# A change to a kernel

A Trainium2 kernel in Tile for eight cores. Each change is traced through the code before it is run; then its result is given, and at the end why.

## The inputs

From the reference program:

~~~python
D_MODEL = 1024
BATCH = 1
SEQ = 512
DEPTH = 1
D_MIX = D_MODEL
D_A = D_MIX // 2
A_GROUPS = 4
A_DH = D_A // A_GROUPS
A_CHUNK = 128
D_B = D_MIX - D_A
B_HEADS = 8
B_DH = D_B // B_HEADS
B_BLOCK = 256
B_TOPK = 3
B_QCHUNK = 64
D_IN_PROJ = 2 * D_A + 3 * D_B
D_PLE = 256
N_GROUPS = 4
EXP_PER_GROUP = 8
N_EXPERTS = N_GROUPS * EXP_PER_GROUP
D_FF_EXP = 256
TOP_K_EXP = 2
MOE_TCHUNK = 2048
EPS = 1e-6
NEG = -1e30
kernel_name = "hymba_gmlp_moba_hiermoe_block"
_drawn_inputs = setup_float32
def setup_float32(seed: int = 0) -> dict:
    key = jax.random.key(0)
    ks = jax.random.split(key, 24)
    f = jnp.float32
    nrm = lambda k, shape, s: jax.random.normal(k, shape, f) * s
    gain = lambda k, shape: 1.0 + 0.05 * jax.random.normal(k, shape, f)
    L = DEPTH
    return {
        "x": jax.random.normal(ks[0], (BATCH, SEQ, D_MODEL), f),
        "p": jax.random.normal(ks[1], (DEPTH, BATCH, SEQ, D_PLE), f),
        "g_mix": gain(ks[2], (L, D_MODEL)),
        "w_in": nrm(ks[3], (L, D_MODEL, D_IN_PROJ), D_MODEL ** -0.5),
        "g_v_a": gain(ks[4], (L, D_A)),
        "w_s": nrm(ks[5], (L, A_GROUPS, A_CHUNK, A_CHUNK), A_CHUNK ** -0.5),
        "b_s": 1.0 + 0.1 * jax.random.normal(ks[6], (L, A_GROUPS, A_CHUNK), f),
        "g_q": gain(ks[7], (L, B_DH)),
        "g_k": gain(ks[8], (L, B_DH)),
        "g_out_a": gain(ks[9], (L, D_A)),
        "g_out_b": gain(ks[10], (L, D_B)),
        "w_out": nrm(ks[11], (L, D_MIX, D_MODEL), D_MIX ** -0.5),
        "g_ffn": gain(ks[12], (L, D_MODEL)),
        "w_group": nrm(ks[13], (L, D_MODEL, N_GROUPS), D_MODEL ** -0.5),
        "w_expert": nrm(ks[14], (L, D_MODEL, N_EXPERTS), D_MODEL ** -0.5),
        "w_gate_e": nrm(ks[15], (L, N_EXPERTS, D_MODEL, D_FF_EXP), D_MODEL ** -0.5),
        "w_up_e": nrm(ks[16], (L, N_EXPERTS, D_MODEL, D_FF_EXP), D_MODEL ** -0.5),
        "w_down_e": nrm(ks[17], (L, N_EXPERTS, D_FF_EXP, D_MODEL), D_FF_EXP ** -0.5),
        "g_ple": gain(ks[18], (L, D_MODEL)),
        "w_ple": nrm(ks[19], (L, D_PLE, D_MODEL), D_PLE ** -0.5),
        "w_ple_gate": nrm(ks[20], (L, D_MODEL, D_MODEL), D_MODEL ** -0.5),
    }
def setup_float32(seed=0):
    import zlib
    import numpy as np
    out = dict(_drawn_inputs(seed))
    spreads = {}
    factors = {'g_ple': 8.0}
    for name, (base, spread) in spreads.items():
        noise = np.random.default_rng([zlib.crc32(name.encode()), seed]).standard_normal(out[name].shape)
        drawn = base * np.exp(spread * noise) if base else spread * noise
        out[name] = __import__('jax').numpy.asarray(drawn.astype(out[name].dtype))
    for name, factor in factors.items():
        out[name] = (out[name] * factor).astype(out[name].dtype)
    return out
def setup_inputs():
    return {k: jnp.asarray(v).astype(jnp.bfloat16) for k, v in setup_float32(0).items()}
~~~

## The kernel

This version passes the check below. Lines that stand in the diff are not repeated here, as marked.

~~~python
import concourse.bass as bass
from concourse import mybir
from concourse.masks import make_identity
BF = mybir.dt.bfloat16
F32 = mybir.dt.float32
U32 = mybir.dt.uint32
AF = mybir.ActivationFunctionType
ALU = mybir.AluOpType
AX = mybir.AxisListType.X
ALL = ("core_a", "core_b", "hbm")
GRP = ("core_a", "core_b")
RG = [list(range(8))]
EPS = 1e-6
NEG = -1e30
def input_shard_spec():
    return {
        "p": (None, None, ALL, None),
        "g_v_a": (None, ALL),
        "w_s": (None, GRP, None, None),
        "b_s": (None, GRP, None),
        "w_gate_e": (None, ALL, None, None),
        "w_up_e": (None, ALL, None, None),
        "w_down_e": (None, ALL, None, None),
    }
def kernel(tc, ins, outs):
    nc = tc.nc
# ... lines 27 to 75 stand in the diff
        iota1 = st([128, 128], BF, "iota1")
# ... lines 77 to 133 stand in the diff
        rsv = st([128, 4], F32, "rsv")
        lnv = st([128, 4], F32, "lnv")
        A.activation(lnv[:], ssv[:], AF.Ln, bias=epst[:, 0:1], scale=1.0 / 128)
# ... lines 137 to 305 stand in the diff
        pTs = st([128, 2, 64], BF, "pTs")
        V.tensor_copy(pTs[:].rearrange("p k t -> p (k t)"), tpp[:, 0:128])
        pp = pm("pp")
        for m in range(8):
            for k in range(2):
# ... lines 311 to 321 stand in the diff
        for j in range(3):
# ... lines 323 to 337 stand in the diff
                    mm = hh * 4 + m
                    for j in range(4):
                        T.matmul(g[:, m * 128:(m + 1) * 128], lhsT=hx[:, j, mm * 128:(mm + 1) * 128], rhs=P[:, e, j], start=j == 0, stop=j == 3)
                if hh:
# ... lines 342 to 423 stand in the diff
~~~

## The check

Each version is built for the chip and then run in the instruction-level simulator with its race detector on. The run must end, and the outputs must be finite and agree with the reference within bounds. A version can fail by a data race, a semaphore race, a deadlock, NaN or inf, wrong values, a read of memory that it has not written, or a refusal by the build. The simulator fills memory that was never written with NaN and refuses most reads of bytes that still belong to an earlier tile. Tile gives a tile its slot at its first write; tiles of one tag take their slots in the order in which the code first writes them, while other ready work may be reordered; a deadlock over slots is found when the kernel is built.

## Change 1, to the kernel above

~~~diff
--- before.py
+++ after.py
@@ -27,49 +27,58 @@
     V, A, G, T, S = nc.vector, nc.scalar, nc.gpsimd, nc.tensor, nc.sync
     pid = S.partition_id()
     pidv = V.partition_id()
-    with tc.sbuf_pool(name="sb", bufs=1) as sb, tc.psum_pool(name="ps", bufs=1) as ps:
-        def st(shape, dt, name):
-            return sb.tile(shape, dt, name=name)
+    vhalf = (pidv % 2) * 64
+    eoff = pidv * 4
+    order = tc.manual_schedule(engines={mybir.EngineType.PE, mybir.EngineType.Activation})
+    with tc.sbuf_pool(name="sb", bufs=1) as sb, tc.psum_pool(name="ps", bufs=1) as ps, order:
+        def st(shape, dt, name, tag=None, bufs=1):
+            if tag is None:
+                return sb.tile(shape, dt, name=name)
+            return sb.tile(shape, dt, name=name, tag=tag, bufs=bufs)
         def pt(name):
             return ps.tile([128, 1024], BF, name=name, tag="t", bufs=2)
         def pm(name):
             return ps.tile([128, 512], F32, name=name, tag="m", bufs=6)
-        x_sb = sb.tile([128, 4, 1024], BF, name="x_sb", tag="x8")
+        g_raw = st([8, 128], BF, "g_raw")
+        A.dma_start(out=g_raw[:], in_=ins["g_mix"][0].rearrange("(k p) -> k p", p=128))
+        x_sb = st([128, 4, 1024], BF, "x_sb", "x8")
         xv = ins["x"][0].rearrange("(n p) d -> p n d", p=128)
         for j in range(4):
-            S.dma_start(out=x_sb[:, j], in_=xv[:, j])
-        w = st([128, 8, 6, 64], BF, "w")
+            A.dma_start(out=x_sb[:, j], in_=xv[:, j])
+        w = st([128, 8, 384], BF, "w")
         W = ins["w_in"][0].rearrange("(k p) c -> p k c", p=128)
         own = pid * 64
-        par = (pid + 1 - 2 * (pid % 2)) * 64
-        for i, off in enumerate((own, 512 + own, 512 + par, 1024 + own, 1536 + own, 2048 + own)):
-            S.dma_start(out=w[:, :, i], in_=W[:, :, bass.ds(off, 64)])
-        g_raw = st([40, 128], BF, "g_raw")
-        V.memset(g_raw[:], 0.0)
-        G.dma_start(out=g_raw[0:8], in_=ins["g_mix"][0].rearrange("(k p) -> k p", p=128))
-        G.dma_start(out=g_raw[32:33, 0:64], in_=ins["g_q"][0:1])
-        G.dma_start(out=g_raw[33:34, 0:64], in_=ins["g_k"][0:1])
-        G.dma_start(out=g_raw[34:35], in_=ins["b_s"][0])
-        ws_raw = st([128, 128], BF, "ws_raw")
-        G.dma_start(out=ws_raw[:], in_=ins["w_s"][0, 0])
-        gv_b = st([128, 64], BF, "gv_b")
-        G.dma_start(out=gv_b[:], in_=ins["g_v_a"][0:1].to_broadcast([128, 64]))
-        G.dma_start(out=g_raw[8:16], in_=ins["g_ffn"][0].rearrange("(k p) -> k p", p=128))
-        G.dma_start(out=g_raw[16:24], in_=ins["g_ple"][0].rearrange("(k p) -> k p", p=128))
-        G.dma_start(out=g_raw[24:32, 0:64], in_=ins["g_out_a"][0].rearrange("(k p) -> k p", p=64))
-        G.dma_start(out=g_raw[24:32, 64:128], in_=ins["g_out_b"][0].rearrange("(k p) -> k p", p=64))
+        S.dma_start(out=w[:, :, 0:64], in_=W[:, :, bass.ds(own, 64)])
+        S.dma_start(out=w[:, :, 64:192], in_=W[:, :, bass.ds(512 + (pid // 2) * 128, 128)])
+        for i in range(3):
+            S.dma_start(out=w[:, :, 192 + i * 64:256 + i * 64], in_=W[:, :, bass.ds(1024 + 512 * i + own, 64)])
         idn = st([128, 128], BF, "idn")
         make_identity(nc, idn[:])
+        r_raw = st([32, 128], BF, "r_raw")
+        V.memset(r_raw[:], 0.0)
+        ws_raw = st([128, 128], BF, "ws_raw")
+        gv_b = st([128, 64], BF, "gv_b")
+        G.dma_start(out=r_raw[24:25, 0:64], in_=ins["g_q"][0:1])
+        G.dma_start(out=r_raw[25:26, 0:64], in_=ins["g_k"][0:1])
+        G.dma_start(out=r_raw[26:27], in_=ins["b_s"][0])
+        G.dma_start(out=ws_raw[:], in_=ins["w_s"][0, 0])
+        G.dma_start(out=gv_b[:], in_=ins["g_v_a"][0:1].to_broadcast([128, 64]))
         cmask = st([128, 128], BF, "cmask")
         V.memset(cmask[:], 0.0)
         G.affine_select(out=cmask[:], in_=cmask[:], compare_op=ALU.is_ge, fill=NEG, base=0,
                         pattern=[[-1, 128]], channel_multiplier=1)
+        G.dma_start(out=r_raw[0:8], in_=ins["g_ffn"][0].rearrange("(k p) -> k p", p=128))
+        G.dma_start(out=r_raw[8:16], in_=ins["g_ple"][0].rearrange("(k p) -> k p", p=128))
+        G.dma_start(out=r_raw[16:24, 0:64], in_=ins["g_out_a"][0].rearrange("(k p) -> k p", p=64))
+        G.dma_start(out=r_raw[16:24, 64:128], in_=ins["g_out_b"][0].rearrange("(k p) -> k p", p=64))
+        epst = st([128, 1], F32, "epst")
+        V.memset(epst[:], EPS)
+        ones = st([128, 128], BF, "ones")
+        V.memset(ones[:], 1.0)
         hones = st([128, 128], BF, "hones")
         V.memset(hones[:], 0.0)
         V.memset(hones[0:64, 0:64], 1.0)
         V.memset(hones[64:128, 64:128], 1.0)
-        ones = st([128, 128], BF, "ones")
-        V.memset(ones[:], 1.0)
         ltri = st([128, 128], BF, "ltri")
         G.affine_select(out=ltri[:], in_=ones[:], compare_op=ALU.is_gt, fill=0.0, base=0,
                         pattern=[[1, 128]], channel_multiplier=-1)
@@ -77,57 +86,84 @@
         G.iota(iota1[:], pattern=[[1, 128]], base=1, channel_multiplier=0, allow_small_or_imprecise_dtypes=True)
         iota32 = st([64, 32], F32, "iota32")
         G.iota(iota32[:], pattern=[[1, 32]], base=0, channel_multiplier=0, allow_small_or_imprecise_dtypes=True)
-        epst = st([128, 1], F32, "epst")
-        V.memset(epst[:], EPS)
-        def rsqrt_mean(out, in_, n):
-            tmp = st(list(out.shape), F32, "rs_tmp")
-            A.activation(tmp[:], in_, AF.Ln, bias=epst[0:out.shape[0], 0:1], scale=1.0 / n)
-            A.activation(out, tmp[:], AF.Exp, scale=-0.5)
-        xT = st([128, 8, 512], BF, "xT")
+        xo_raw = st([64, 1024], BF, "xo_raw")
+        S.dma_start(out=xo_raw[:], in_=ins["x"][0, bass.ds(own, 64)])
+        wo = st([128, 8, 1024], BF, "wo")
+        S.dma_start(out=wo[0:64], in_=ins["w_out"][0, 0:512].rearrange("(r p) d -> p r d", p=64))
+        S.dma_start(out=wo[64:128], in_=ins["w_out"][0, 512:1024].rearrange("(r p) d -> p r d", p=64))
+        wr = st([128, 8, 36], BF, "wr")
+        S.dma_start(out=wr[:, :, 0:32], in_=ins["w_expert"][0].rearrange("(k p) e -> p k e", p=128))
+        S.dma_start(out=wr[:, :, 32:36], in_=ins["w_group"][0].rearrange("(k p) e -> p k e", p=128))
+        p_sb = st([64, 256], BF, "p_sb")
+        S.dma_start(out=p_sb[:], in_=ins["p"][0, 0])
+        wp = st([128, 2, 1024], BF, "wp")
+        S.dma_start(out=wp[:], in_=ins["w_ple"][0].rearrange("(k p) d -> p k d", p=128))
+        wg = st([128, 4, 8, 256], BF, "wg")
+        wu = st([128, 4, 8, 256], BF, "wu")
+        wd = st([128, 4, 2, 1024], BF, "wd")
+        for e in range(4):
+            S.dma_start(out=wg[:, e], in_=ins["w_gate_e"][0, e].rearrange("(k p) f -> p k f", p=128))
+            S.dma_start(out=wu[:, e], in_=ins["w_up_e"][0, e].rearrange("(k p) f -> p k f", p=128))
+            S.dma_start(out=wd[:, e], in_=ins["w_down_e"][0, e].rearrange("(k p) f -> p k f", p=128))
+        wpg = st([128, 8, 1024], BF, "wpg")
+        for h in range(2):
+            S.dma_start(out=wpg[:, 4 * h:4 * h + 4], in_=ins["w_ple_gate"][0, 512 * h:512 * h + 512].rearrange("(k p) d -> p k d", p=128))
+        A.preload_act_table_set("natural_log_exp_and_others")
+        t = pt("gt")
+        T.transpose(t[:, 0:8], g_raw[:], idn[0:8, 0:8])
+        gmx = st([128, 8], F32, "gmx")
+        V.tensor_copy(gmx[:], t[:, 0:8])
+        xT = st([128, 8, 512], BF, "xT", "xT8")
         junk = st([128, 1024], BF, "junk")
         ssx = st([128, 4], F32, "ssx")
-        A.preload_act_table_set("natural_log_exp_and_others")
         for j in range(4):
             t = pt("xt")
             for k in range(8):
                 T.transpose(t[:, k * 128:(k + 1) * 128], x_sb[:, j, k * 128:(k + 1) * 128], idn[:])
-            V.tensor_copy(xT[:, :, j * 128:(j + 1) * 128], t[:].rearrange("p (k q) -> p k q", k=8))
+            V.tensor_tensor(xT[:, :, j * 128:(j + 1) * 128], t[:].rearrange("p (k q) -> p k q", k=8),
+                            gmx[:].unsqueeze(2).to_broadcast([128, 8, 128]), op=ALU.mult)
             A.activation(junk[:], x_sb[:, j], AF.Square, accum_out=ssx[:, j:j + 1])
         rsx = st([128, 4], F32, "rsx")
-        rsqrt_mean(rsx[:], ssx[:], 1024)
-        t = pt("gt")
-        T.transpose(t[:, 0:40], g_raw[:], idn[0:40, 0:40])
-        gT = st([128, 40], F32, "gT")
-        V.tensor_copy(gT[:], t[:, 0:40])
+        lnx = st([128, 4], F32, "lnx")
+        A.activation(lnx[:], ssx[:], AF.Ln, bias=epst[:, 0:1], scale=1.0 / 1024)
+        A.activation(rsx[:], lnx[:], AF.Exp, scale=-0.5)
+        A.preload_act_table(AF.Gelu_apprx_tanh)
+        ga = st([128, 4, 192], BF, "ga")
+        qkv = st([128, 4, 3, 64], BF, "qkv")
+        for i in range(4):
+            a = pm("pa")
+            for k in range(8):
+                T.matmul(a[:, 0:192], lhsT=xT[:, k, i * 128:(i + 1) * 128], rhs=w[:, k, 0:192], start=k == 0, stop=k == 7)
+            A.activation(ga[:, i], a[:, 0:192], AF.Gelu_apprx_tanh, scale=rsx[:, i:i + 1])
+        A.preload_act_table_set("natural_log_exp_and_others")
+        ssqk = st([128, 4, 2], F32, "ssqk")
+        for i in range(4):
+            a = pm("pb")
+            for k in range(8):
+                T.matmul(a[:, 0:192], lhsT=xT[:, k, i * 128:(i + 1) * 128], rhs=w[:, k, 192:384], start=k == 0, stop=k == 7)
+            for q in range(2):
+                A.activation(junk[:, 0:64], a[:, 64 * q:64 * q + 64], AF.Square, scale=rsx[:, i:i + 1], accum_out=ssqk[:, i, q:q + 1])
+            V.tensor_scalar(qkv[:, i].rearrange("p a b -> p (a b)"), a[:, 0:192], rsx[:, i:i + 1], None, op0=ALU.mult)
+        lnq = st([128, 8], F32, "lnq")
+        rsqk = st([128, 4, 2], F32, "rsqk")
+        A.activation(lnq[:], ssqk[:].rearrange("p i a -> p (i a)"), AF.Ln, bias=epst[:, 0:1], scale=1.0 / 64)
+        A.activation(rsqk[:].rearrange("p i a -> p (i a)"), lnq[:], AF.Exp, scale=-0.5)
+        qn = st([128, 4, 2, 64], BF, "qn")
+        V.tensor_tensor(qn[:], qkv[:, :, 0:2], rsqk[:].unsqueeze(3).to_broadcast([128, 4, 2, 64]), op=ALU.mult)
+        t = pt("gt2")
+        T.transpose(t[:, 0:32], r_raw[:], idn[0:32, 0:32])
+        gT = st([128, 32], F32, "gT")
+        V.tensor_copy(gT[:], t[:, 0:32])
         gqk = st([64, 1], F32, "gqk")
-        V.scalar_tensor_tensor(out=gqk[:], in0=gT[0:64, 32:33], scalar=0.125, in1=gT[0:64, 33:34], op0=ALU.mult, op1=ALU.mult)
+        V.scalar_tensor_tensor(out=gqk[:], in0=gT[0:64, 24:25], scalar=0.125, in1=gT[0:64, 25:26], op0=ALU.mult, op1=ALU.mult)
         wst = st([128, 128], BF, "wst")
         G.affine_select(out=ws_raw[:], in_=ws_raw[:], compare_op=ALU.is_ge, fill=0.0, base=0,
                         pattern=[[-1, 128]], channel_multiplier=1)
         t = pt("wt")
         T.transpose(t[:, 0:128], ws_raw[:], idn[:])
         V.tensor_copy(wst[:], t[:, 0:128])
-        xo = st([128, 8, 64], BF, "xo")
-        V.tensor_copy(xo[:], xT[:, :, bass.ds(pidv * 64, 64)])
-        for g in range(2):
-            for k in range(8):
-                V.tensor_scalar(w[:, k, 3 * g:3 * g + 3], w[:, k, 3 * g:3 * g + 3], gT[:, k:k + 1], None, op0=ALU.mult)
-        ga = st([128, 4, 3, 64], BF, "ga")
-        qkv = st([128, 4, 3, 64], BF, "qkv")
-        for i in range(4):
-            a = pm("pa")
-            for k in range(8):
-                T.matmul(a[:, 0:192], lhsT=xT[:, k, i * 128:(i + 1) * 128], rhs=w[:, k, 0:3].rearrange("p a b -> p (a b)"), start=k == 0, stop=k == 7)
-            A.activation(ga[:, i].rearrange("p a b -> p (a b)"), a[:, 0:192], AF.Gelu_apprx_tanh, scale=rsx[:, i:i + 1])
-        A.preload_act_table_set("natural_log_exp_and_others")
-        for i in range(4):
-            a = pm("pb")
-            for k in range(8):
-                T.matmul(a[:, 0:192], lhsT=xT[:, k, i * 128:(i + 1) * 128], rhs=w[:, k, 3:6].rearrange("p a b -> p (a b)"), start=k == 0, stop=k == 7)
-            V.tensor_scalar(qkv[:, i].rearrange("p a b -> p (a b)"), a[:, 0:192], rsx[:, i:i + 1], None, op0=ALU.mult)
-        ycat = st([128, 4, 2, 64], BF, "ycat")
+        gav = ga[:, :, 64:192]
         sqv = st([128, 4, 128], BF, "sqv")
-        gav = ga[:, :, 1:3].rearrange("p i a b -> p i (a b)")
         V.tensor_tensor(sqv[:], gav, gav, op=ALU.mult)
         ssv = st([128, 4], F32, "ssv")
         V.reduce_sum(ssv[:], sqv[:], axis=AX)
@@ -137,169 +173,85 @@
         A.activation(rsv[:], lnv[:], AF.Exp, scale=-0.5)
         vn = st([128, 4, 64], BF, "vn")
         for i in range(4):
-            V.scalar_tensor_tensor(out=vn[:, i], in0=ga[:, i, 1], scalar=rsv[:, i:i + 1], in1=gv_b[:], op0=ALU.mult, op1=ALU.mult)
-        mx = pm("mx")
-        T.matmul(mx[:, 0:256], lhsT=wst[:], rhs=vn[:].rearrange("p i b -> p (i b)"), start=True, stop=True)
-        V.scalar_tensor_tensor(out=ycat[:, :, 0], in0=mx[:, 0:256].rearrange("p (i b) -> p i b", i=4), scalar=gT[:, 34:35], in1=ga[:, :, 0], op0=ALU.add, op1=ALU.mult)
-        sqk = st([128, 4, 2, 64], BF, "sqk")
-        V.tensor_tensor(sqk[:], qkv[:, :, 0:2], qkv[:, :, 0:2], op=ALU.mult)
-        ssqk = st([128, 8], F32, "ssqk")
-        V.reduce_sum(ssqk[:], sqk[:].rearrange("p i a b -> p (i a) b"), axis=AX)
-        lnq = st([128, 8], F32, "lnq")
-        rsqk = st([128, 4, 2], F32, "rsqk")
-        A.activation(lnq[:], ssqk[:], AF.Ln, bias=epst[:, 0:1], scale=1.0 / 64)
-        A.activation(rsqk[:].rearrange("p i a -> p (i a)"), lnq[:], AF.Exp, scale=-0.5)
-        qn = st([128, 4, 2, 64], BF, "qn")
-        V.tensor_tensor(qn[:], qkv[:, :, 0:2], rsqk[:].unsqueeze(3).to_broadcast([128, 4, 2, 64]), op=ALU.mult)
+            V.scalar_tensor_tensor(out=vn[:, i], in0=ga[:, i, bass.ds(64 + vhalf, 64)], scalar=rsv[:, i:i + 1], in1=gv_b[:], op0=ALU.mult, op1=ALU.mult)
         tq = pt("tq")
-        for i in range(4):
-            for a in range(2):
+        for a in range(2):
+            for i in range(4):
                 T.transpose(tq[0:64, a * 512 + i * 128:a * 512 + (i + 1) * 128], qn[:, i, a], idn[:])
         qkT = st([64, 2, 512], BF, "qkT")
+        V.tensor_scalar(qkT[:, 0], tq[0:64, 0:512], gqk[:, 0:1], None, op0=ALU.mult)
         A.activation(qkT[:, 1], tq[0:64, 512:1024], AF.Copy)
-        V.tensor_scalar(qkT[:, 0], tq[0:64, 0:512], gqk[:, 0:1], None, op0=ALU.mult)
         nmx = st([128, 4], F32, "nmx")
         rsum = st([128, 4], F32, "rsum")
         rinv = st([128, 4], F32, "rinv")
+        sc = {}
+        pr = {}
         for i in (3, 2, 1, 0):
             n = (i + 1) * 128
-            s = pm("sc")
+            s = sc[i] = pm("sc")
             T.matmul(s[:, 0:n], lhsT=qkT[:, 0, i * 128:n], rhs=qkT[:, 1, 0:n], start=True, stop=False)
             T.matmul(s[:, i * 128:n], lhsT=idn[:], rhs=cmask[:], start=False, stop=True)
             V.tensor_reduce(nmx[:, i:i + 1], s[:, 0:n], axis=AX, op=ALU.max, negate=True)
-            pr = sb.tile([128, 512], BF, name="pr", tag="pr", bufs=2)
-            A.activation(pr[:, 0:n], s[:, 0:n], AF.Exp, bias=nmx[:, i:i + 1], accum_out=rsum[:, i:i + 1])
-            tp = pt("tp")
+            pr[i] = st([128, n], BF, "pr%d" % i)
+            A.activation(pr[i][:], s[:, 0:n], AF.Exp, bias=nmx[:, i:i + 1], accum_out=rsum[:, i:i + 1])
+            V.reciprocal(rinv[:, i:i + 1], rsum[:, i:i + 1])
+            V.tensor_scalar(pr[i][:], pr[i][:], rinv[:, i:i + 1], None, op0=ALU.mult)
+        mx = pm("mx")
+        T.matmul(mx[:, 0:256], lhsT=wst[:], rhs=vn[:].rearrange("p i b -> p (i b)"), start=True, stop=True)
+        ya = st([128, 4, 64], BF, "ya")
+        V.scalar_tensor_tensor(out=ya[:], in0=mx[:, 0:256].rearrange("p (i b) -> p i b", i=4), scalar=gT[:, 26:27], in1=ga[:, :, 0:64], op0=ALU.add, op1=ALU.mult)
+        yT = st([128, 512], BF, "yT")
+        o = pm("o")
+        prT = st([128, 4, 512], BF, "prT")
+        def pv(i):
             for b in range(i + 1):
-                T.transpose(tp[:, b * 128:(b + 1) * 128], pr[:, b * 128:(b + 1) * 128], idn[:])
-            prT = sb.tile([128, 512], BF, name="prT", tag="prT", bufs=2)
-            V.tensor_copy(prT[:, 0:n], tp[:, 0:n])
-            o = pm("o")
+                T.matmul(o[64:128, i * 128:(i + 1) * 128], lhsT=qkv[:, b, 2], rhs=prT[:, i, b * 128:(b + 1) * 128], start=b == 0, stop=b == i)
+        tp = pt("tp")
+        for i in (3, 2):
             for b in range(i + 1):
-                T.matmul(o[:, 0:64], lhsT=prT[:, b * 128:(b + 1) * 128], rhs=qkv[:, b, 2], start=b == 0, stop=b == i)
-            V.reciprocal(rinv[:, i:i + 1], rsum[:, i:i + 1])
-            V.tensor_scalar(ycat[:, i, 1], o[:, 0:64], rinv[:, i:i + 1], None, op0=ALU.mult)
+                T.transpose(tp[:, (3 - i) * 512 + b * 128:(3 - i) * 512 + (b + 1) * 128], pr[i][:, b * 128:(b + 1) * 128], idn[:])
+            n = (i + 1) * 128
+            if i == 3:
+                V.tensor_copy(prT[:, i, 0:n], tp[:, 0:n])
+            else:
+                A.activation(prT[:, i, 0:n], tp[:, 512:512 + n], AF.Copy)
         ty = pt("ty")
         for i in range(4):
-            T.transpose(ty[:, i * 128:(i + 1) * 128], ycat[:, i].rearrange("p a b -> p (a b)"), idn[:])
-        yT = st([128, 512], BF, "yT")
-        V.tensor_copy(yT[:], ty[:, 0:512])
+            T.transpose(ty[0:64, i * 128:(i + 1) * 128], ya[:, i], idn[:])
+        A.activation(yT[0:64], ty[0:64, 0:512], AF.Copy)
+        pv(3)
+        tp = pt("tp1")
+        for i in (1, 0):
+            for b in range(i + 1):
+                T.transpose(tp[:, (1 - i) * 256 + b * 128:(1 - i) * 256 + (b + 1) * 128], pr[i][:, b * 128:(b + 1) * 128], idn[:])
+        V.tensor_copy(prT[:, 1, 0:256], tp[:, 0:256])
+        V.tensor_copy(prT[:, 0, 0:128], tp[:, 256:384])
+        pv(2)
+        pv(1)
+        pv(0)
+        V.tensor_copy(yT[64:128], o[64:128])
         yr = st([128, 8, 64], BF, "yr")
         with tc.collective(replica_groups=RG, shared_outs=[yr[:]], sems=1) as cc:
             (rv,) = cc.sems
             inc = cc.remote_dma_broadcast_einops(yr[:], yT[:], remote_sem=rv, rearrange="R p (S t) -> S p R t")
             cc.wait_inc(rv, inc, acquire=[yr[:]])
-        wo = st([128, 8, 1024], BF, "wo")
-        S.dma_start(out=wo[0:64], in_=ins["w_out"][0, 0:512].rearrange("(r p) d -> p r d", p=64))
-        S.dma_start(out=wo[64:128], in_=ins["w_out"][0, 512:1024].rearrange("(r p) d -> p r d", p=64))
-        wr = st([128, 8, 36], BF, "wr")
-        S.dma_start(out=wr[:, :, 0:32], in_=ins["w_expert"][0].rearrange("(k p) e -> p k e", p=128))
-        S.dma_start(out=wr[:, :, 32:36], in_=ins["w_group"][0].rearrange("(k p) e -> p k e", p=128))
-        wg = st([128, 4, 8, 256], BF, "wg")
-        wu = st([128, 4, 8, 256], BF, "wu")
-        wd = st([128, 4, 2, 1024], BF, "wd")
-        for e in range(4):
-            S.dma_start(out=wg[:, e], in_=ins["w_gate_e"][0, e].rearrange("(k p) f -> p k f", p=128))
-            S.dma_start(out=wu[:, e], in_=ins["w_up_e"][0, e].rearrange("(k p) f -> p k f", p=128))
-            S.dma_start(out=wd[:, e], in_=ins["w_down_e"][0, e].rearrange("(k p) f -> p k f", p=128))
-        p_sb = st([64, 256], BF, "p_sb")
-        S.dma_start(out=p_sb[:], in_=ins["p"][0, 0])
-        wp = st([128, 2, 1024], BF, "wp")
-        S.dma_start(out=wp[:], in_=ins["w_ple"][0].rearrange("(k p) d -> p k d", p=128))
-        wpg = st([128, 8, 1024], BF, "wpg")
-        for h in range(2):
-            S.dma_start(out=wpg[:, 4 * h:4 * h + 4], in_=ins["w_ple_gate"][0, 512 * h:512 * h + 512].rearrange("(k p) d -> p k d", p=128))
-        def colsum_rsqrt(sq, lhs, n, name):
-            s = pm("cs")
-            for k in range(8):
-                T.matmul(s[:, 0:64], lhsT=lhs[:], rhs=sq[:, k], start=k == 0, stop=k == 7)
+        def bk(g):
+            return g.unsqueeze(2).to_broadcast([128, 8, 64])
+        def bt(r):
+            return r.unsqueeze(1).to_broadcast([128, 8, 64])
+        def colsum_rsqrt(s, n, name):
             ln = st([128, 64], F32, name + "l")
             rs = st([128, 64], F32, name + "r")
             A.activation(ln[:], s[:, 0:64], AF.Ln, bias=epst[:, 0:1], scale=1.0 / n)
             A.activation(rs[:], ln[:], AF.Exp, scale=-0.5)
             return rs
-        def bk(g):
-            return g.unsqueeze(2).to_broadcast([128, 8, 64])
-        def bt(r):
-            return r.unsqueeze(1).to_broadcast([128, 8, 64])
-        ysq = st([128, 8, 64], BF, "ysq")
-        V.tensor_tensor(ysq[:], yr[:], yr[:], op=ALU.mult)
-        rsy = colsum_rsqrt(ysq, hones, 512, "rsy")
-        yg = st([128, 8, 64], F32, "yg")
-        V.tensor_tensor(yg[:], yr[:], bk(gT[:, 24:32]), op=ALU.mult)
-        yn = st([128, 8, 64], BF, "yn")
-        V.tensor_tensor(yn[:], yg[:], bt(rsy[:]), op=ALU.mult)
-        ph = pm("ph")
-        for m in range(8):
-            for r in range(8):
-                T.matmul(ph[:, m * 64:(m + 1) * 64], lhsT=wo[:, r, m * 128:(m + 1) * 128], rhs=yn[:, r], start=r == 0, stop=r == 7)
-        h = st([128, 8, 64], F32, "h")
-        V.tensor_tensor(h[:], ph[:].rearrange("p (m t) -> p m t", m=8), xo[:], op=ALU.add)
-        hsq = st([128, 8, 64], BF, "hsq")
-        A.activation(hsq[:], h[:], AF.Square)
-        rsh = colsum_rsqrt(hsq, ones, 1024, "rsh")
-        hg = st([128, 8, 64], F32, "hg")
-        V.tensor_tensor(hg[:], h[:], bk(gT[:, 8:16]), op=ALU.mult)
-        hn = st([128, 8, 64], BF, "hn")
-        V.tensor_tensor(hn[:], hg[:], bt(rsh[:]), op=ALU.mult)
-        th = pt("th")
+        t = pt("xot")
         for k in range(8):
-            T.transpose(th[0:64, k * 128:(k + 1) * 128], hn[:, k], idn[:])
-        snd = st([64, 1024], BF, "snd")
-        V.tensor_copy(snd[:], th[0:64])
-        hx = st([128, 4, 1024], BF, "hx")
-        with tc.collective(replica_groups=RG, shared_outs=[hx[:]], sems=1) as cc:
-            (rv,) = cc.sems
-            inc = cc.remote_dma_broadcast_einops(hx[:], snd[:], remote_sem=rv, repeat="R (j p) f -> S (R p) j f", sizes={"j": 4})
-            cc.wait_inc(rv, inc, acquire=[hx[:]])
-        pl = pm("pl")
-        for k in range(8):
-            T.matmul(pl[0:64, 0:36], lhsT=hn[:, k], rhs=wr[:, k], start=k == 0, stop=k == 7)
-        lg = st([64, 40], F32, "lg")
-        V.memset(lg[:], NEG)
-        V.tensor_copy(lg[:, 0:36], pl[0:64, 0:36])
-        gm = st([64, 8], F32, "gm")
-        gi = st([64, 8], U32, "gi")
-        V.max(gm[:], lg[:, 32:40])
-        V.max_index(gi[:], gm[:], lg[:, 32:40])
-        ngm = st([64, 1], F32, "ngm")
-        V.tensor_scalar(ngm[:], gm[:, 0:1], -1.0, None, op0=ALU.mult)
-        gex = st([64, 4], F32, "gex")
-        gsum = st([64, 1], F32, "gsum")
-        A.activation(gex[:], lg[:, 32:36], AF.Exp, bias=ngm[:, 0:1], accum_out=gsum[:])
-        gif = st([64, 1], F32, "gif")
-        V.tensor_copy(gif[:], gi[:, 0:1])
-        pen = st([64, 4], F32, "pen")
-        V.tensor_scalar(pen[:], iota32[:, 0:4], gif[:, 0:1], NEG, op0=ALU.not_equal, op1=ALU.mult)
-        em = st([64, 4, 8], F32, "em")
-        V.tensor_tensor(em[:], lg[:, 0:32].rearrange("p (g e) -> p g e", g=4), pen[:].unsqueeze(2).to_broadcast([64, 4, 8]), op=ALU.add)
-        e8 = st([64, 8], F32, "e8")
-        ei = st([64, 8], U32, "ei")
-        emf = em[:].rearrange("p g e -> p (g e)")
-        V.max(e8[:], emf)
-        V.max_index(ei[:], e8[:], emf)
-        eif = st([64, 2], F32, "eif")
-        V.tensor_copy(eif[:], ei[:, 0:2])
-        dl = st([64, 1], F32, "dl")
-        V.tensor_tensor(dl[:], e8[:, 1:2], e8[:, 0:1], op=ALU.subtract)
-        ex = st([64, 1], F32, "ex")
-        A.activation(ex[:], dl[:], AF.Exp)
-        den = st([64, 1], F32, "den")
-        V.scalar_tensor_tensor(out=den[:], in0=ex[:], scalar=1.0, in1=gsum[:], op0=ALU.add, op1=ALU.mult)
-        cw = st([64, 2], F32, "cw")
-        V.reciprocal(cw[:, 0:1], den[:])
-        V.tensor_tensor(cw[:, 1:2], cw[:, 0:1], ex[:], op=ALU.mult)
-        c1 = st([64, 32], F32, "c1")
-        c2 = st([64, 32], F32, "c2")
-        cmb = st([64, 32], BF, "cmb")
-        V.tensor_scalar(c1[:], iota32[:], eif[:, 0:1], cw[:, 0:1], op0=ALU.is_equal, op1=ALU.mult)
-        V.tensor_scalar(c2[:], iota32[:], eif[:, 1:2], cw[:, 1:2], op0=ALU.is_equal, op1=ALU.mult)
-        V.tensor_tensor(cmb[:], c1[:], c2[:], op=ALU.add)
-        cx = st([128, 4, 32], BF, "cx")
-        with tc.collective(replica_groups=RG, shared_outs=[cx[:]], sems=1) as cc:
-            (rv,) = cc.sems
-            inc = cc.remote_dma_broadcast_einops(cx[:], cmb[:], remote_sem=rv, repeat="R (j p) f -> S (R p) j f", sizes={"j": 4})
-            cc.wait_inc(rv, inc, acquire=[cx[:]])
+            T.transpose(t[:, k * 64:(k + 1) * 64], xo_raw[:, k * 128:(k + 1) * 128], idn[0:64, 0:64])
+        xo = st([128, 8, 64], BF, "xo")
+        V.tensor_copy(xo[:].rearrange("p k t -> p (k t)"), t[:, 0:512])
+        for r in range(8):
+            V.tensor_scalar(wo[:, r], wo[:, r], gT[:, 16 + r:17 + r], None, op0=ALU.mult)
         tpp = pt("tpp")
         for k in range(2):
             T.transpose(tpp[:, k * 64:(k + 1) * 64], p_sb[:, k * 128:(k + 1) * 128], idn[0:64, 0:64])
@@ -311,11 +263,102 @@
                 T.matmul(pp[:, m * 64:(m + 1) * 64], lhsT=wp[:, k, m * 128:(m + 1) * 128], rhs=pTs[:, k], start=k == 0, stop=k == 1)
         ple = st([128, 8, 64], BF, "ple")
         A.activation(ple[:].rearrange("p m t -> p (m t)"), pp[:], AF.Copy)
+        wrf = st([128, 8, 36], F32, "wrf")
+        V.tensor_copy(wrf[:], wr[:])
+        ysq = st([128, 8, 64], BF, "ysq", "sq")
+        V.tensor_tensor(ysq[:], yr[:], yr[:], op=ALU.mult)
+        s = pm("cs")
+        for k in range(8):
+            T.matmul(s[:, 0:64], lhsT=hones[:], rhs=ysq[:, k], start=k == 0, stop=k == 7)
+        rsy = colsum_rsqrt(s, 512, "rsy")
+        yn = st([128, 8, 64], BF, "yn")
+        V.tensor_tensor(yn[:], yr[:], bt(rsy[:]), op=ALU.mult)
+        ph = pm("ph")
+        for m in range(8):
+            for r in range(8):
+                T.matmul(ph[:, m * 64:(m + 1) * 64], lhsT=wo[:, r, m * 128:(m + 1) * 128], rhs=yn[:, r], start=r == 0, stop=r == 7)
+        h = st([128, 8, 64], F32, "h")
+        V.tensor_tensor(h[:], ph[:].rearrange("p (m t) -> p m t", m=8), xo[:], op=ALU.add)
+        hg = st([128, 8, 64], BF, "hg")
+        V.tensor_tensor(hg[:], h[:], bk(gT[:, 0:8]), op=ALU.mult)
+        hsq = st([128, 8, 64], BF, "hsq", "sq")
+        A.activation(hsq[:], h[:], AF.Square)
+        th = pt("th")
+        for k in range(8):
+            T.transpose(th[0:64, k * 128:(k + 1) * 128], hg[:, k], idn[:])
+        snd = st([64, 1024], BF, "snd")
+        V.tensor_copy(snd[:], th[0:64])
+        hx = st([128, 4, 1024], BF, "hx")
+        with tc.collective(replica_groups=RG, shared_outs=[hx[:]], sems=1) as cc:
+            (rv,) = cc.sems
+            inc = cc.remote_dma_broadcast_einops(hx[:], snd[:], remote_sem=rv, repeat="R (j p) f -> S (R p) j f", sizes={"j": 4})
+            cc.wait_inc(rv, inc, acquire=[hx[:]])
+        hgf = st([128, 8, 64], F32, "hgf")
+        V.tensor_tensor(hgf[:], h[:], bk(gT[:, 0:8]), op=ALU.mult)
+        ph2 = pm("hs")
+        for k in range(8):
+            T.matmul(ph2[0:64, 0:1], lhsT=hsq[:, k], rhs=ones[:, 0:1], start=k == 0, stop=k == 7)
+        lnh = st([64, 1], F32, "lnh")
+        rsh = st([64, 1], F32, "rsh")
+        A.activation(lnh[:], ph2[0:64, 0:1], AF.Ln, bias=epst[0:64, 0:1], scale=1.0 / 1024)
+        A.activation(rsh[:], lnh[:], AF.Exp, scale=-0.5)
+        pl = pm("pl")
+        for k in range(8):
+            T.matmul(pl[0:64, 0:36], lhsT=hgf[:, k], rhs=wrf[:, k], start=k == 0, stop=k == 7)
+        lg = st([64, 40], F32, "lg")
+        V.memset(lg[:], NEG)
+        V.tensor_scalar(lg[:, 0:36], pl[0:64, 0:36], rsh[:, 0:1], None, op0=ALU.mult)
+        gm = st([64, 8], F32, "gm")
+        gi = st([64, 8], U32, "gi")
+        V.max(gm[:], lg[:, 32:40])
+        ngm = st([64, 1], F32, "ngm")
+        V.tensor_scalar(ngm[:], gm[:, 0:1], -1.0, None, op0=ALU.mult)
+        gex = st([64, 4], F32, "gex")
+        gsum = st([64, 1], F32, "gsum")
+        A.activation(gex[:], lg[:, 32:36], AF.Exp, bias=ngm[:, 0:1], accum_out=gsum[:])
+        V.max_index(gi[:], gm[:], lg[:, 32:40])
+        gif = st([64, 1], F32, "gif")
+        V.tensor_copy(gif[:], gi[:, 0:1])
+        pen = st([64, 4], F32, "pen")
+        V.tensor_scalar(pen[:], iota32[:, 0:4], gif[:, 0:1], NEG, op0=ALU.not_equal, op1=ALU.mult)
+        em = st([64, 4, 8], F32, "em")
+        V.tensor_tensor(em[:], lg[:, 0:32].rearrange("p (g e) -> p g e", g=4), pen[:].unsqueeze(2).to_broadcast([64, 4, 8]), op=ALU.add)
+        e8 = st([64, 8], F32, "e8")
+        ei = st([64, 8], U32, "ei")
+        emf = em[:].rearrange("p g e -> p (g e)")
+        V.max(e8[:], emf)
+        dl = st([64, 1], F32, "dl")
+        V.tensor_tensor(dl[:], e8[:, 1:2], e8[:, 0:1], op=ALU.subtract)
+        ex = st([64, 1], F32, "ex")
+        A.activation(ex[:], dl[:], AF.Exp)
         A.preload_act_table(AF.Silu)
-        co = st([128, 4, 4], BF, "co")
-        V.tensor_copy(co[:], cx[:, :, bass.ds(pidv * 4, 4)])
+        V.max_index(ei[:], e8[:], emf)
+        eif = st([64, 2], F32, "eif")
+        V.tensor_copy(eif[:], ei[:, 0:2])
+        den = st([64, 1], F32, "den")
+        V.scalar_tensor_tensor(out=den[:], in0=ex[:], scalar=1.0, in1=gsum[:], op0=ALU.add, op1=ALU.mult)
+        cw = st([64, 2], F32, "cw")
+        V.reciprocal(cw[:, 0:1], den[:])
+        V.tensor_tensor(cw[:, 1:2], cw[:, 0:1], ex[:], op=ALU.mult)
+        c1 = st([64, 32], F32, "c1")
+        c2 = st([64, 32], F32, "c2")
+        cmb = st([64, 33], BF, "cmb")
+        V.tensor_copy(cmb[:, 32:33], rsh[:])
+        V.tensor_scalar(c1[:], iota32[:], eif[:, 0:1], cw[:, 0:1], op0=ALU.is_equal, op1=ALU.mult)
+        V.tensor_scalar(c2[:], iota32[:], eif[:, 1:2], cw[:, 1:2], op0=ALU.is_equal, op1=ALU.mult)
+        V.tensor_tensor(cmb[:, 0:32], c1[:], c2[:], op=ALU.add)
+        cx = st([128, 4, 33], BF, "cx")
+        with tc.collective(replica_groups=RG, shared_outs=[cx[:]], sems=1) as cc:
+            (rv,) = cc.sems
+            inc = cc.remote_dma_broadcast_einops(cx[:], cmb[:], remote_sem=rv, repeat="R (j p) f -> S (R p) j f", sizes={"j": 4})
+            cc.wait_inc(rv, inc, acquire=[cx[:]])
+        macc = st([128, 8, 512], BF, "macc", "xT8")
+        G.memset(macc[:], 0.0)
+        co = st([128, 4, 5], F32, "co")
+        V.tensor_copy(co[:, :, 0:4], cx[:, :, bass.ds(eoff, 4)])
+        V.tensor_copy(co[:, :, 4:5], cx[:, :, 32:33])
         mk = st([128, 4, 4], BF, "mk")
-        V.tensor_scalar(mk[:], co[:], 0.0, None, op0=ALU.is_gt)
+        V.tensor_scalar(mk[:], co[:, :, 0:4], 0.0, None, op0=ALU.is_gt)
         pk = pm("pk")
         pkv = pk[:, 0:16].rearrange("p (j e) -> p j e", j=4)
         T.matmul(pk[:, 0:16], lhsT=ltri[:], rhs=mk[:].rearrange("p j e -> p (j e)"), start=True, stop=False)
@@ -323,15 +366,19 @@
             T.matmul(pkv[:, j + 1:4], lhsT=ones[:], rhs=mk[:, j:j + 1].to_broadcast([128, 3 - j, 4]), start=False, stop=j == 2)
         rk = st([128, 16], F32, "rk")
         V.scalar_tensor_tensor(out=rk[:], in0=pk[:, 0:16], scalar=1.0, in1=mk[:].rearrange("p j e -> p (j e)"), op0=ALU.add, op1=ALU.mult)
+        pn = pm("pn")
+        for j in range(4):
+            T.matmul(pn[:, 0:4], lhsT=ones[:], rhs=mk[:, j], start=j == 0, stop=j == 3)
         P = st([128, 4, 4, 128], BF, "P")
-        for e in range(4):
+        Q = st([128, 4, 4, 128], BF, "Q")
+        def onehots(e):
             for j in range(4):
-                V.tensor_scalar(P[:, e, j], iota1[:], rk[:, j * 4 + e:j * 4 + e + 1], None, op0=ALU.is_equal)
-        Sc = st([128, 4, 512], BF, "Sc")
-        cs = st([128, 4], F32, "cs")
-        ye = st([128, 4, 1024], BF, "ye")
-        for e in range(4):
-            xe = sb.tile([128, 8, 128], BF, name="xe", tag="xe", bufs=2)
+                V.tensor_scalar(P[:, e, j], iota1[:], rk[:, j * 4 + e:j * 4 + e + 1], co[:, j, 4:5], op0=ALU.is_equal, op1=ALU.mult)
+        def onehots_c(e):
+            for j in range(4):
+                V.tensor_scalar(Q[:, e, j], iota1[:], rk[:, j * 4 + e:j * 4 + e + 1], co[:, j, e:e + 1], op0=ALU.is_equal, op1=ALU.mult)
+        def gather(e):
+            xe = st([128, 8, 128], BF, "xe", "xe", 2)
             for hh in range(2):
                 g = pm("g")
                 for m in range(4):
@@ -342,82 +389,115 @@
                     A.activation(xe[:, 4:8].rearrange("p m s -> p (m s)"), g[:], AF.Copy)
                 else:
                     V.tensor_copy(xe[:, 0:4].rearrange("p m s -> p (m s)"), g[:])
-            pc = pm("pc")
-            for j in range(4):
-                T.matmul(pc[:, 0:1], lhsT=P[:, e, j], rhs=co[:, j, e:e + 1], start=j == 0, stop=j == 3)
-            V.tensor_copy(cs[:, e:e + 1], pc[:, 0:1])
+            return xe
+        def scat(e, out):
             tsc = pt("tsc")
             for j in range(4):
-                T.transpose(tsc[:, j * 128:(j + 1) * 128], P[:, e, j], idn[:])
-            V.tensor_copy(Sc[:, e].rearrange("p (R j q) -> p j R q", R=8, j=4), tsc[:, 0:512].rearrange("p (j R q) -> p j R q", j=4, R=8))
+                T.transpose(tsc[:, j * 128:(j + 1) * 128], Q[:, e, j], idn[:])
+            V.tensor_copy(out.rearrange("p (R j q) -> p j R q", R=8, j=4), tsc[:, 0:512].rearrange("p (j R q) -> p j R q", j=4, R=8))
+        def gate_up(e, xe):
             gu = pm("gu")
             for m, wt in enumerate((wg, wg, wu, wu)):
                 f = (m % 2) * 128
                 for k in range(8):
                     T.matmul(gu[:, m * 128:(m + 1) * 128], lhsT=wt[:, e, k, f:f + 128], rhs=xe[:, k], start=k == 0, stop=k == 7)
-            sl = sb.tile([128, 256], BF, name="sl", tag="sl", bufs=2)
+            sl = st([128, 256], BF, "sl", "sl", 2)
             A.activation(sl[:], gu[:, 0:256], AF.Silu)
-            aT = sb.tile([128, 2, 128], BF, name="aT", tag="aT", bufs=2)
+            aT = st([128, 2, 128], BF, "aT", "aT", 2)
             V.tensor_tensor(aT[:].rearrange("p f s -> p (f s)"), gu[:, 256:512], sl[:], op=ALU.mult)
+            return aT
+        def down(e, aT, out):
             for hh in range(2):
                 d = pm("d")
                 for f in range(2):
                     T.matmul(d[:], lhsT=aT[:, f], rhs=wd[:, e, f, hh * 512:(hh + 1) * 512], start=f == 0, stop=f == 1)
                 if hh:
-                    A.activation(ye[:, e, 512:1024], d[:], AF.Copy, scale=cs[:, e:e + 1])
+                    A.activation(out[:, 512:1024], d[:], AF.Copy)
                 else:
-                    V.tensor_scalar(ye[:, e, 0:512], d[:], cs[:, e:e + 1], None, op0=ALU.mult)
+                    V.tensor_copy(out[:, 0:512], d[:])
+        Sc = st([128, 4, 512], BF, "Sc")
+        ye = st([128, 4, 1024], BF, "ye")
+        xe, aT = {}, {}
+        onehots(0)
+        onehots(1)
+        xe[0] = gather(0)
+        onehots_c(0)
+        onehots(2)
+        xe[1] = gather(1)
+        scat(0, Sc[:, 0])
+        onehots_c(1)
+        onehots(3)
+        aT[0] = gate_up(0, xe[0])
+        xe[2] = gather(2)
+        scat(1, Sc[:, 1])
+        onehots_c(2)
+        aT[1] = gate_up(1, xe[1])
+        down(0, aT[0], ye[:, 0])
+        xe[3] = gather(3)
+        scat(2, Sc[:, 2])
+        onehots_c(3)
+        aT[2] = gate_up(2, xe[2])
+        down(1, aT[1], ye[:, 1])
+        scat(3, Sc[:, 3])
+        aT[3] = gate_up(3, xe[3])
+        down(2, aT[2], ye[:, 2])
+        down(3, aT[3], ye[:, 3])
         A.preload_act_table_set("natural_log_exp_and_others")
         rec = st([128, 2, 8, 256], BF, "rec")
-        h2 = st([128, 8, 64], F32, "h2")
         for hh in range(2):
-            mo = sb.tile([128, 8, 4, 64], BF, name="mo", tag="mo", bufs=2)
+            mo = st([128, 8, 4, 64], BF, "mo", "mo", 2)
             for m in range(4):
                 mm = hh * 4 + m
                 q = pm("q")
                 for e in range(4):
                     T.matmul(q[:], lhsT=ye[:, e, mm * 128:(mm + 1) * 128], rhs=Sc[:, e], start=e == 0, stop=e == 3)
-                qv = q[:].rearrange("p (S t) -> p S t", S=8)
-                if m % 2:
-                    A.activation(mo[:, :, m], qv, AF.Copy)
-                else:
-                    V.tensor_copy(mo[:, :, m], qv)
+                V.tensor_tensor(mo[:, :, m], q[:].rearrange("p (S t) -> p S t", S=8), macc[:, mm].rearrange("p (S t) -> p S t", S=8), op=ALU.add)
             with tc.collective(replica_groups=RG, shared_outs=[rec[:, hh]], sems=1) as cc:
                 (rv,) = cc.sems
                 inc = cc.remote_dma_broadcast_einops(rec[:, hh], mo[:].rearrange("p S m t -> p S (m t)"), remote_sem=rv, rearrange="R p S f -> S p R f")
                 cc.wait_inc(rv, inc, acquire=[rec[:, hh]])
+        h2 = st([128, 8, 64], F32, "h2")
+        qsq = st([128, 8, 64], BF, "qsq", "sq")
+        hp = st([128, 8, 64], BF, "hp")
+        s = pm("cs")
+        pg = [pm("pga"), pm("pgb")]
+        for hh in range(2):
+            m4 = slice(4 * hh, 4 * hh + 4)
             pr2 = pm("pr2")
             for r in range(8):
                 T.matmul(pr2[:, 0:256], lhsT=idn[:], rhs=rec[:, hh, r], start=r == 0, stop=r == 7)
-            V.tensor_tensor(h2[:, 4 * hh:4 * hh + 4].rearrange("p m t -> p (m t)"), pr2[:, 0:256], h[:, 4 * hh:4 * hh + 4].rearrange("p m t -> p (m t)"), op=ALU.add)
-        qsq = st([128, 8, 64], BF, "qsq")
-        A.activation(qsq[:], h2[:], AF.Square)
-        hp = st([128, 8, 64], BF, "hp")
-        V.tensor_tensor(hp[:], h2[:], bk(gT[:, 16:24]), op=ALU.mult)
-        rsp = colsum_rsqrt(qsq, ones, 1024, "rsp")
-        pg = pm("pg")
-        for m in range(8):
-            for k in range(8):
-                T.matmul(pg[:, m * 64:(m + 1) * 64], lhsT=wpg[:, k, m * 128:(m + 1) * 128], rhs=hp[:, k], start=k == 0, stop=k == 7)
+            V.tensor_tensor(h2[:, m4], pr2[:, 0:256].rearrange("p (m t) -> p m t", m=4), h[:, m4], op=ALU.add)
+            A.activation(qsq[:, m4], h2[:, m4], AF.Square)
+            V.tensor_tensor(hp[:, m4], h2[:, m4], gT[:, 8 + 4 * hh:12 + 4 * hh].unsqueeze(2).to_broadcast([128, 4, 64]), op=ALU.mult)
+            for k in range(4 * hh, 4 * hh + 4):
+                T.matmul(s[:, 0:64], lhsT=ones[:], rhs=qsq[:, k], start=k == 0, stop=k == 7)
+            for m in range(8):
+                for k in range(4 * hh, 4 * hh + 4):
+                    T.matmul(pg[hh][:, m * 64:(m + 1) * 64], lhsT=wpg[:, k, m * 128:(m + 1) * 128], rhs=hp[:, k], start=k % 4 == 0, stop=k % 4 == 3)
+        rsp = colsum_rsqrt(s, 1024, "rsp")
         A.preload_act_table(AF.Sigmoid)
+        zl = st([128, 8, 64], F32, "zl")
+        V.tensor_copy(zl[:].rearrange("p m t -> p (m t)"), pg[0][:])
         z = st([128, 8, 64], F32, "z")
-        V.tensor_tensor(z[:], pg[:].rearrange("p (m t) -> p m t", m=8), bt(rsp[:]), op=ALU.mult)
         sg = st([128, 8, 64], BF, "sg")
-        A.activation(sg[:], z[:], AF.Sigmoid)
-        pv = st([128, 8, 64], F32, "pv")
-        V.tensor_tensor(pv[:], sg[:], ple[:], op=ALU.mult)
         oT = st([128, 8, 64], BF, "oT")
-        V.tensor_tensor(oT[:], pv[:], h2[:], op=ALU.add)
+        fin = st([64, 1024], BF, "fin")
+        fx = [st([128, 4, 512], BF, "fx%d" % i, "fx%d" % i) for i in range(2)]
         to = pt("to")
-        for m in range(8):
-            T.transpose(to[0:64, m * 128:(m + 1) * 128], oT[:, m], idn[:])
-        fin = st([64, 1024], BF, "fin")
-        V.tensor_copy(fin[:], to[0:64])
-        fx = sb.tile([128, 4, 1024], BF, name="fx", tag="x8")
-        with tc.collective(replica_groups=RG, shared_outs=[fx[:]], sems=1) as cc:
-            (rv,) = cc.sems
-            inc = cc.remote_dma_broadcast_einops(fx[:], fin[:], remote_sem=rv, repeat="R (j p) f -> S (R p) j f", sizes={"j": 4})
-            cc.wait_inc(rv, inc, acquire=[fx[:]])
-        ov = outs[0][0].rearrange("(R j q) d -> R q j d", R=8, j=4)
-        for r in range(8):
-            (S if r % 2 else A).dma_start(out=ov[r], in_=fx[r * 16:(r + 1) * 16])
+        ov = outs[0][0].rearrange("(P j) d -> P j d", j=4)
+        for hh in range(2):
+            m4 = slice(4 * hh, 4 * hh + 4)
+            rb = rsp[:].unsqueeze(1).to_broadcast([128, 4, 64])
+            V.tensor_tensor(z[:, m4], pg[1][:, 256 * hh:256 * hh + 256].rearrange("p (m t) -> p m t", m=4), zl[:, m4], op=ALU.add)
+            V.tensor_tensor(z[:, m4], z[:, m4], rb, op=ALU.mult)
+            A.activation(sg[:, m4], z[:, m4], AF.Sigmoid)
+            V.tensor_tensor(sg[:, m4], sg[:, m4], ple[:, m4], op=ALU.mult)
+            V.tensor_tensor(oT[:, m4], sg[:, m4], h2[:, m4], op=ALU.add)
+            for m in range(4 * hh, 4 * hh + 4):
+                T.transpose(to[0:64, m * 128:(m + 1) * 128], oT[:, m].rearrange("p (q j) -> p j q", j=4), idn[:])
+            V.tensor_copy(fin[:, 512 * hh:512 * hh + 512], to[0:64, 512 * hh:512 * hh + 512])
+            with tc.collective(replica_groups=RG, shared_outs=[fx[hh][:]], sems=1) as cc:
+                (rv,) = cc.sems
+                inc = cc.remote_dma_broadcast_einops(fx[hh][:], fin[:, 512 * hh:512 * hh + 512], remote_sem=rv, repeat="R (j p) f -> S (R p) j f", sizes={"j": 4})
+                cc.wait_inc(rv, inc, acquire=[fx[hh][:]])
+            S.dma_start(out=ov[:, :, 512 * hh:512 * hh + 512], in_=fx[hh][:])
~~~

### Trace

1. The hunks, in order.
 - Setup: `manual_schedule` for PE and Activation; `st` gains tag and bufs; `x_sb` loads on A; `w` becomes [128,8,384]; `g_raw` splits into `g_raw` [8,128] and `r_raw` [32,128].
 - Weight loads move up; `xo_raw` is new; `gmx` is folded into `xT` (tag `xT8`).
 - Attention: `pr0`..`pr3`, `prT` [128,4,512], PV written straight into `o[64:128]`.
 - Router: fp32 `hgf` and `wrf`; `rsh` sent as column 32 of `cmb`/`cx`.
 - MoE: scaled one-hots `P` and `Q`, staggered experts, `macc`, unread `pn`.
 - Tail: the reduction and gate split in halves, `pga`/`pgb`, `fx0`/`fx1`, a new token order in the output.

2. Do the new gain indices match the rows? `r_raw` rows 0:8 hold g_ffn, 8:16 g_ple, 16:24 the two output gains, 24 g_q, 25 g_k, 26 b_s. Reads are `gT[:, 0:8]` for `hg`, `8 + 4 * hh` for `hp`, `16 + r` for `wo`, 24 and 25 for `gqk`, 26 for `ya`. All agree. The memset covers the unwritten row tails, and `g_raw` is filled completely by its DMA.

3. Does `w` hold the right columns? For pid 3: own = 192; columns 64:192 come from 512+128 = 640..767; core 3's own v is 704..767, local offset 64 + `vhalf` = 128. For pid 2, `vhalf` is 0 and own v is 640..703. The last three blocks are q, k, v at 1024, 1536, 2048 plus own. `vhalf` is a V register used in V instructions, while `own` is used by S. This closes.

4. Are the norms still applied once? `xT` carries g_mix; `rsx` is the Gelu scale and the `qkv` multiplier. The Square takes `scale=rsx` with `accum_out=ssqk`, which equals the sum over scaled q or k. `junk` is rewritten only by ACT. Good.

5. Can fixed PE and ACT orders deadlock over tag `t`, with two slots? PE writes `tp`, then `ty`, then `pv(3)`, then `tp1`. `tp1` takes `tp`'s slot, whose readers are the V copy of `prT[:,3]` and the ACT copy of `prT[:,2]`. That ACT copy stands before the `yT[0:64]` copy and needs only PE work already issued. No cycle. Tag `m`: four `sc`, `mx` and `o` make six, each read by V or ACT without waiting on a later bank.

6. Does PV accumulate correctly? The output is partitions 64:128, `lhsT` is 64 columns wide, so the column position is 64. Order is i=3 (b=0..3), 2, 1, 0, each group closed before the next start. A start clears bits, not data, in the bank and quadrants written, as the Trainium skill's PSUM page states, so the finished columns 384:512 survive. `pr[i]` was multiplied by `rinv` first, so the sum needs no later division.

7. Does tag `sq` overwrite a live tile? `ysq` is last read by the `hones` matmuls; `hsq` comes after `h`, which depends on those. `hsq` is last read by the `hs` matmuls; `qsq` is far behind. `macc` takes `xT`'s slot only after the projections; `xo` no longer reads `xT`. The zero memset is by GpSimd in SBUF, which is legal.

8. Are routing and one-hots equivalent? `hx` carries h times g_ffn unnormalised; `P` carries one-hot times `co[:, j, 4:5]`, the token's `rsh`, so `xe` is normalised. `Q` carries the combine weight, transposed into `Sc`; `ye` is unscaled. Unselected tokens have rank 0, which never equals iota 1..128. Logits are scaled by `rsh` out of PSUM. `cx` column 32 is written for all tokens by the collective. `pn` is written and never read, so it supplies no value.

9. Expert rotation with two slots: `xe[2]` follows `gate_up(0)`; `xe[3]` follows `gate_up(1)`; `aT[2]` follows `down(0)`; `aT[3]` follows `down(1)`. ACT copies and Silus stand in the same order as PE's banks. This holds for the first, middle and last expert.

10. The tail banks: `pr2`, `s`, `pga`, `pr2`, `pgb` are five of six. `s` stays open over both halves (k=0..7) in its own bank, so no other start clears it. `pga` and `pgb` close separately and are added through `zl`, giving each V add one PSUM input.

11. Output order: the transposed view puts token 4q+j at partition j*16+q. The broadcast puts it at partition R*16+q, column j; `(P j)` writes row 4(16R+q)+j = 64R+4q+j. Correct. `fx` halves have separate tiles and semaphores, and the store reads after `acquire`.

12. Is there space? Summed name by name, large tiles give 216768 bytes and the small ones about 2.7 KB, about 219.4 KB. The Trainium skill's SBUF page gives 224 KiB active, 229376 bytes, and about 208 KiB, 212992, after descriptor scratch. The sum is above the second by some 6 KB. Whether `sbuf_pool` holds every released name for the whole kernel is not shown; `x_sb`, `w`, `qkT`, `sqv` and `prT`, over 21 KB, are dead before `ye`, `rec`, `mo` and `fx` are first written. This is not settled either way.

13. The arithmetic, layouts and slot orders all close. The riskiest access is `macc` over `xT`, closed by the projections preceding it. The open risk is a space refusal, resting on unprinted pool accounting. The forecast is a pass, with that reservation.

Verdict before the run: it passes the check (chance of passing: 62 in 100).

### Result

The version was refused by the build.

~~~text
AssertionError: matmul: the stationary operand (lhsT) lowers to [[512, 128], [1, 4], [4, 16]], which must be a [K, M] pattern with exactly one free dimension (got 3 dims including the partition dim); slice or rearrange lhsT so its free dims merge (the compiler back end: "RHS AP can only have one free dimension")
~~~

## Trying a fix

The build refuses a stationary operand of [[512, 128], [1, 4], [4, 16]]: 128 partitions at row step 512, then 4 elements at step 1 and 16 at step 4. `oT` has a row of 8 * 64 = 512 elements, and `oT[:, m].rearrange("p (q j) -> p j q", j=4)` gives exactly j (step 1, count 4) and q (step 4, count 16). These cannot merge, and a transpose takes its data as `lhsT`, which allows one free dimension. Change 1 set this off by adding the token permutation in that last transpose. A repair has to give PE a contiguous block and still deliver token 4q+j at partition j*16+q, since `ov` and the broadcast rely on it. VectorE already writes `oT`, so its addition can store in permuted order. Adding per m keeps every operand at two free dimensions. The other printed transposes take plain slices.

~~~diff
--- before.py
+++ after.py
@@ -493,7 +493,9 @@
             A.activation(sg[:, m4], z[:, m4], AF.Sigmoid)
             V.tensor_tensor(sg[:, m4], sg[:, m4], ple[:, m4], op=ALU.mult)
-            V.tensor_tensor(oT[:, m4], sg[:, m4], h2[:, m4], op=ALU.add)
             for m in range(4 * hh, 4 * hh + 4):
-                T.transpose(to[0:64, m * 128:(m + 1) * 128], oT[:, m].rearrange("p (q j) -> p j q", j=4), idn[:])
+                V.tensor_tensor(oT[:, m].rearrange("p (j q) -> p q j", j=4), sg[:, m].rearrange("p (q j) -> p q j", j=4),
+                                h2[:, m].rearrange("p (q j) -> p q j", j=4), op=ALU.add)
+            for m in range(4 * hh, 4 * hh + 4):
+                T.transpose(to[0:64, m * 128:(m + 1) * 128], oT[:, m], idn[:])
             V.tensor_copy(fin[:, 512 * hh:512 * hh + 512], to[0:64, 512 * hh:512 * hh + 512])
             with tc.collective(replica_groups=RG, shared_outs=[fx[hh][:]], sems=1) as cc:
~~~

Each `oT[:, m]` is now 64 contiguous elements, so the stationary pattern has one free dimension. Element j*16+q receives the sum for token 4q+j, which keeps the output order. No tile or byte is added; six more VectorE additions are. The refusal came before the space and slot checks could show, so the total of about 219 KB, above 212992 bytes if every name keeps its room, remains the main risk, followed by the fixed PE and ACT orders. Chance of passing: 66 in 100.

The patched version was refused by the build.

~~~text
ValueError: Not enough space for pool "sb" with 214.875 kb per partition, max_allocated=0 in MemoryType.SB. There was 207.8740234375 kb per partition left
Pool allocated at kernel.py:33
~~~

### A second try, on top of the first

The first fault is gone: the stationary pattern is accepted, and a space fault that it hid now shows. Pool "sb", opened with `bufs=1`, needs 214.875 KB per partition and 207.8740234375 KB were left, a shortage of 7.0009765625 KB. `st` without a tag gives each name its own room for the whole pool. Change 1 added `prT` at 4 KB, `Q` at 4 KB, `macc` in the slot of `xT`, and split `fx` into `fx0` and `fx1` with tags of their own. The old `fx` reused tag `x8`; now `x_sb` alone holds its 8 KB to the end. A repair has to free at least 7.001 KB, here by sharing it between tiles that never live together. `ye` is 4 * 1024 * 2 bytes, also 8 KB, and is written only by VectorE and ScalarE in `down`, long after the transposes and Squares that read `x_sb`. Giving `ye` tag `x8` recovers the whole amount with one line.

~~~diff
--- before.py
+++ after.py
@@ -417,5 +417,5 @@
                     V.tensor_copy(out[:, 0:512], d[:])
         Sc = st([128, 4, 512], BF, "Sc")
-        ye = st([128, 4, 1024], BF, "ye")
+        ye = st([128, 4, 1024], BF, "ye", "x8")
         xe, aT = {}, {}
         onehots(0)
~~~

The pool falls by 8 KB to 206.875 KB, just under 207.874. Both tiles of `x8` have the same size, and `x_sb` is written first. The first write of `ye` waits for transposes and Squares on which `xT` and `rsx` already depend, so no wait cycle arises. No remote write touches that slot. What remains is a fault in the parts not yet checked: the fixed PE and ACT orders, or a race in the split output. Chance of passing: 77 in 100.

The patched version passed the check.

The check passes, so the patch cures both refusals for it; the patched version was not run on a chip. Permuting per m costs six more VectorE additions than one per half, and `ye` now waits for the last reads of `x_sb`. `fx0` and `fx1` keep their own slots; tagging one of them was another place to save, but one alone frees 4 KB. "Change 1 added `prT` at 4 KB" is false: it held two 1 KB buffers before and grew by 2 KB. The first try's "has to give PE a contiguous block" is too strict: the message asks for exactly one free dimension, which may have a step.

## Why change 1 failed

Two free dims merge only if the outer step equals inner step times inner count; here that needs 1 = 4 × 16. The one-dimension rule comes from the message. Before the change the transpose took plain `oT[:, m]`.

Space: without `offset=`, names share room in a pool only through a tag, however early one dies. The old `fx` took no room of its own, because it shared `x8`; change 1 gave `fx0` and `fx1` 8 KB of their own, which is more than the shortage.

On a chip. The build refuses this version, so no program exists and nothing reaches a chip.

The trace in hindsight. Step 11 went wrong. It took the view "puts token 4q+j at partition j*16+q" and checked only where tokens land: the arithmetic is right, but the operand's legality was assumed. The printed contrast was available: the other changed transposes take plain or contiguous inputs, such as `ya[:, i]` and `hg[:, k]`. This was the only one given a reordered view.

Step 10 checked VectorE's single PSUM input in the tail, but no step checked the tail's TensorE operands. Step 13's "The arithmetic, layouts and slot orders all close" was therefore too wide.

Step 12 came close. Its sum of about 219.4 KB, in thousands of bytes, compares with the pool's 214.875 × 1024 = 220032 bytes. It then left the matter open because `x_sb` and others die early. The second refusal settles that: without `offset=`, early death frees nothing for another name unless the two share a tag. Step 13 rightly kept space as the open risk, and it would have stopped this version had the transpose been legal.

To carry over. When a change gives a transpose or matmul a rearranged or sliced view as its stationary operand, write the view as step and count pairs and check that its free dims merge into one; a correct token order does not show that the operand is accepted. When it also adds tiles or drops a shared tag, add up the pool by tag and, without `offset=`, count a dead tile in full unless a later tile shares its tag.
